# Attention stage: score tiles widened to two PSUM banks, transposition ring cut to three banks, one output accumulator, with the matching counters and instruction order

A Trainium2 kernel in raw Bass, reviewed for correctness before it was run.

## The reference

~~~python
import jax, jax.numpy as jnp
from jax import lax
import numpy as np
D_MODEL = 1024
BATCH = 1
SEQ = 2048
DEPTH = 2
CHUNK = 64
N_MIXERS = 2
N_ATTN_LAYERS = (DEPTH + 1) // 2
N_RNN_LAYERS = DEPTH // 2
ATTN_HEADS = 16
ATTN_HEAD_DIM = D_MODEL // ATTN_HEADS
ATTN_WIDTH = ATTN_HEADS * ATTN_HEAD_DIM
Q_BLOCK = 128
RNN_WIDTH = D_MODEL
RNN_BLOCK_WIDTH = 256
RNN_BLOCKS = RNN_WIDTH // RNN_BLOCK_WIDTH
CONV_WIDTH = 4
LRU_C = 8.0
DEEPNORM_ALPHA = (2.0 * DEPTH) ** 0.25
DEEPNORM_BETA = (8.0 * DEPTH) ** -0.25
LN_EPS = 1e-5
kernel_name = "fox_rglru_deepnorm_hybrid"
def layer_norm(x, g, b):
    xf = x.astype(jnp.float32)
    mu = jnp.mean(xf, axis=-1, keepdims=True)
    var = jnp.mean(jnp.square(xf - mu), axis=-1, keepdims=True)
    y = (xf - mu) * lax.rsqrt(var + LN_EPS) * g.astype(jnp.float32) + b.astype(jnp.float32)
    return y.astype(x.dtype)
def forgetting_attention(x, w_in, b_f, w_out):
    B, S, _ = x.shape
    H, Dh = ATTN_HEADS, ATTN_HEAD_DIM
    proj = jnp.einsum("bsd,de->bse", x, w_in)
    q, k, v, gate = jnp.split(proj[..., :4 * ATTN_WIDTH], 4, axis=-1)
    f_logit = proj[..., 4 * ATTN_WIDTH:].astype(jnp.float32) + b_f.astype(jnp.float32)
    cum = jnp.cumsum(jax.nn.log_sigmoid(f_logit), axis=1).transpose(0, 2, 1)
    def heads(t):
        return t.reshape(B, S, H, Dh).transpose(0, 2, 1, 3)
    q = heads(q) * (Dh ** -0.5)
    k = heads(k)
    v = heads(v)
    outs = []
    for blk in range(S // Q_BLOCK):
        q0 = blk * Q_BLOCK
        q1 = q0 + Q_BLOCK
        s = jnp.einsum("bhqd,bhkd->bhqk", q[:, :, q0:q1], k[:, :, :q1]).astype(jnp.float32)
        s = s + cum[:, :, q0:q1, None] - cum[:, :, None, :q1]
        causal = (q0 + jnp.arange(Q_BLOCK))[:, None] >= jnp.arange(q1)[None, :]
        p = jax.nn.softmax(jnp.where(causal, s, -jnp.inf), axis=-1)
        outs.append(jnp.einsum("bhqk,bhkd->bhqd", p.astype(v.dtype), v[:, :, :q1]))
    o = jnp.concatenate(outs, axis=2).transpose(0, 2, 1, 3).reshape(B, S, ATTN_WIDTH)
    return jnp.einsum("bse,ed->bsd", o * jax.nn.silu(gate), w_out)
def rglru_block(x, w_in, conv_w, conv_b, w_a, b_a, w_i, b_i, lam, w_out):
    B, S, _ = x.shape
    proj = jnp.einsum("bsd,de->bse", x, w_in)
    u, gate = jnp.split(proj, 2, axis=-1)
    u_pad = jnp.pad(u, ((0, 0), (CONV_WIDTH - 1, 0), (0, 0)))
    u = conv_b + sum(u_pad[:, tap:tap + S] * conv_w[tap] for tap in range(CONV_WIDTH))
    ub = u.reshape(B, S, RNN_BLOCKS, RNN_BLOCK_WIDTH)
    r = jax.nn.sigmoid(jnp.einsum("bsnc,ncd->bsnd", ub, w_a).reshape(B, S, RNN_WIDTH) + b_a)
    i = jax.nn.sigmoid(jnp.einsum("bsnc,ncd->bsnd", ub, w_i).reshape(B, S, RNN_WIDTH) + b_i)
    log_a = -LRU_C * r.astype(jnp.float32) * jax.nn.softplus(-lam.astype(jnp.float32))
    a = jnp.exp(log_a)
    bterm = jnp.sqrt(-jnp.expm1(2.0 * log_a)) * (i * u).astype(jnp.float32)
    def combine(left, right):
        a1, b1 = left
        a2, b2 = right
        return a1 * a2, a2 * b1 + b2
    _, h = lax.associative_scan(combine, (a, bterm), axis=1)
    y = h.astype(x.dtype) * jax.nn.silu(gate)
    return jnp.einsum("bse,ed->bsd", y, w_out)
def setup_inputs(seed: int = 0) -> dict:
    key = jax.random.key(seed)
    ks = jax.random.split(key, 16)
    nA, nR = N_ATTN_LAYERS, N_RNN_LAYERS
    f32 = jnp.float32
    x = jax.random.normal(ks[0], (BATCH, SEQ, D_MODEL), f32)
    ln_g = 1.0 + 0.02 * jax.random.normal(ks[1], (DEPTH, D_MODEL), f32)
    ln_b = 0.02 * jax.random.normal(ks[2], (DEPTH, D_MODEL), f32)
    attn_w_in = jax.random.normal(ks[3], (nA, D_MODEL, 4 * ATTN_WIDTH + ATTN_HEADS), f32) * D_MODEL ** -0.5
    attn_b_f = jax.random.uniform(ks[4], (nA, ATTN_HEADS), f32, 1.0, 4.0)
    attn_w_out = jax.random.normal(ks[5], (nA, ATTN_WIDTH, D_MODEL), f32) * (ATTN_WIDTH ** -0.5 * DEEPNORM_BETA)
    rnn_w_in = jax.random.normal(ks[6], (nR, D_MODEL, 2 * RNN_WIDTH), f32) * D_MODEL ** -0.5
    rnn_conv_w = jax.random.normal(ks[7], (nR, CONV_WIDTH, RNN_WIDTH), f32) * CONV_WIDTH ** -0.5
    rnn_conv_b = 0.02 * jax.random.normal(ks[8], (nR, RNN_WIDTH), f32)
    rnn_w_a = jax.random.normal(ks[9], (nR, RNN_BLOCKS, RNN_BLOCK_WIDTH, RNN_BLOCK_WIDTH), f32) * RNN_BLOCK_WIDTH ** -0.5
    rnn_b_a = 0.02 * jax.random.normal(ks[10], (nR, RNN_WIDTH), f32)
    rnn_w_i = jax.random.normal(ks[11], (nR, RNN_BLOCKS, RNN_BLOCK_WIDTH, RNN_BLOCK_WIDTH), f32) * RNN_BLOCK_WIDTH ** -0.5
    rnn_b_i = 0.02 * jax.random.normal(ks[12], (nR, RNN_WIDTH), f32)
    a0 = jax.random.uniform(ks[13], (nR, RNN_WIDTH), f32, 0.9, 0.999)
    rnn_lambda = jnp.log(a0) - jnp.log1p(-a0)
    rnn_w_out = jax.random.normal(ks[14], (nR, RNN_WIDTH, D_MODEL), f32) * (RNN_WIDTH ** -0.5 * DEEPNORM_BETA)
    return {
        "x": x, "ln_g": ln_g, "ln_b": ln_b,
        "attn_w_in": attn_w_in, "attn_b_f": attn_b_f, "attn_w_out": attn_w_out,
        "rnn_w_in": rnn_w_in, "rnn_conv_w": rnn_conv_w, "rnn_conv_b": rnn_conv_b,
        "rnn_w_a": rnn_w_a, "rnn_b_a": rnn_b_a, "rnn_w_i": rnn_w_i, "rnn_b_i": rnn_b_i,
        "rnn_lambda": rnn_lambda, "rnn_w_out": rnn_w_out,
    }
def reference(x, ln_g, ln_b, attn_w_in, attn_b_f, attn_w_out, rnn_w_in, rnn_conv_w,
              rnn_conv_b, rnn_w_a, rnn_b_a, rnn_w_i, rnn_b_i, rnn_lambda, rnn_w_out):
    for layer in range(DEPTH):
        idx = layer // N_MIXERS
        if layer % N_MIXERS == 0:
            h = forgetting_attention(x, attn_w_in[idx], attn_b_f[idx], attn_w_out[idx])
        else:
            h = rglru_block(x, rnn_w_in[idx], rnn_conv_w[idx], rnn_conv_b[idx],
                            rnn_w_a[idx], rnn_b_a[idx], rnn_w_i[idx], rnn_b_i[idx],
                            rnn_lambda[idx], rnn_w_out[idx])
        x = layer_norm(DEEPNORM_ALPHA * x + h, ln_g[layer], ln_b[layer])
    return x
_drawn_inputs = setup_inputs
def setup_inputs(seed=0):
    import zlib
    import numpy as np
    out = dict(_drawn_inputs(seed))
    spreads = {}
    factors = {'rnn_conv_b': 5.87, 'rnn_b_a': 64.0, 'rnn_b_i': 55.859}
    for name, (base, spread) in spreads.items():
        noise = np.random.default_rng([zlib.crc32(name.encode()), seed]).standard_normal(out[name].shape)
        drawn = base * np.exp(spread * noise) if base else spread * noise
        out[name] = __import__('jax').numpy.asarray(drawn.astype(out[name].dtype))
    for name, factor in factors.items():
        out[name] = (out[name] * factor).astype(out[name].dtype)
    return out
~~~

## The kernel before

This version passed the check below.

Parts that the change does not touch are left out, as marked.

~~~python
import itertools
from contextlib import ExitStack
import concourse.bass as bass
from concourse import mybir
P = 128
BANK = 512
ALU = mybir.AluOpType
ACT = mybir.ActivationFunctionType
F32 = mybir.dt.float32
F32R = mybir.dt.float32r
BF16 = mybir.dt.bfloat16
AX_X = mybir.AxisListType.X
HEADS = 16
HEAD_DIM = 64
CONV_WIDTH = 4
LRU_C = 8.0
LN_EPS = 1e-5
ALPHA = (2.0 * 2) ** 0.25
STRIP = 256
MASKED = 1e30
class Alloc:
    def __init__(self, nc, ctx, stage):
        self.nc, self.ctx, self.stage = nc, ctx, stage
    def sb(self, name, shape, dt=F32):
        return self.ctx.enter_context(self.nc.sbuf_tensor(f"{self.stage}_{name}", shape, dt))
    def ps(self, name, shape, dt=F32):
        return self.ctx.enter_context(self.nc.psum_tensor(f"{self.stage}_{name}", shape, dt))
    def sem(self, name):
        return self.nc.alloc_semaphore(f"{self.stage}_{name}")
def raw(ap):
    return ap.bitcast(F32)
HELD = {}
def project(nc, stage, x, w, groups, gate_bias=None, cum=None):
# ... lines 34 to 36 left out
    S, D = x.shape
    KC = D // P
    ST = S // P
    NS = S // BANK
    MT = STRIP // P
    TILES = MT * NS
    RING = 4
    EARLY = 2 * TILES
    w_v = w.rearrange("(c p) f -> p c f", p=P)
    strips = [(kind, col + j * STRIP, j, dst, g) for g, (kind, col, n, dst) in enumerate(groups) for j in range(n)]
    LAST = len(strips)
# ... lines 48 to 60 left out
    with ExitStack() as ctx:
# ... lines 62 to 104 left out
        def _(sp):
# ... lines 106 to 117 left out
            def store(t):
# ... lines 119 to 125 left out
                if kind == "split":
                    sp.dma_start(dst[:, j * STRIP + m * P:j * STRIP + (m + 1) * P, c * BANK:(c + 1) * BANK]
                                 .rearrange("t p s -> p t s"), raw(stg[:, s, :, :])).then_inc(stored[s], 16)
                elif kind == "rows":
                    hs = STRIP // HEAD_DIM
                    out = dst[q * 2 * P:(q + 1) * 2 * P, j * hs:(j + 1) * hs, :]
                    sp.dma_start(out.rearrange("(t p) h e -> p t (h e)", t=2),
                                 raw(stg[:, s, :, :])).then_inc(stored[s], 16)
                else:
                    sp.dma_start(dst[j * STRIP + m * P:j * STRIP + (m + 1) * P, c * BANK:(c + 1) * BANK],
                                 raw(stg[:, s, 0, :])).then_inc(stored[s], 16)
            for t in range(4):
                load_x(t)
# ... lines 139 to 163 left out
        def _(pool):
            nc.gpsimd.memset(ident[:, :], 0.0).then_inc(ident_ready, 1)
            pool.wait_ge(ident_ready, 1)
            nc.gpsimd.affine_select(out=ident[:, :], in_=ident[:, :], compare_op=ALU.not_equal, fill=1.0, base=0,
                                    pattern=[[-1, P]], channel_multiplier=1).then_inc(ident_ready, 1)
            nc.gpsimd.memset(raw(wf[:, :, :, :]), 0.0).then_inc(f_zero, 1)
            for n in range(NS):
                pool.wait_ge(f_dve, 6 * n + 7)
# ... lines 172 to 174 left out
        def _(pe):
            pe.wait_ge(ident_ready, 2)
            def turn(t):
                pe.wait_ge(*slot_sem(t))
                for b in range(2):
                    k = (2 * t + b) % 4
                    wait(pe, high_out, 2 * t + b - 3)
                    wait(pe, low_out, 2 * t + b - 3)
                    for c in range(4):
                        mm = nc.tensor.transpose(tps[k][:, c, :], slot(t)[:, (4 * b + c) * P:(4 * b + c + 1) * P],
                                                 ident[:, :])
                    mm.then_inc(x_turned, 1)
            def dot(out, lhs, rhs):
                for c in range(KC):
# ... lines 189 to 192 left out
            def forget_logits(n):
                pe.wait_ge(f_split, 2)
                dot(tps[n][:, :, :].rearrange("p a b -> p (a b)"), [lambda c, t=t: wf[:, t, c, :] for t in range(2)],
                    [lambda c, t=t: t[:, c, n * BANK:(n + 1) * BANK] for t in (xh, xl)]).then_inc(f_prod, 1)
            def product(t):
                strip, q = place(t)
# ... lines 199 to 202 left out
                if t < EARLY:
                    pe.wait_ge(high_out, 8 * (q % NS) + 8)
                    pe.wait_ge(low_out, 8 * (q % NS) + 8)
                wait(pe, evac_h, t - RING + 1)
# ... lines 207 to 214 left out
                else:
                    mm = dot(psum[t % RING][:, :],
                             [lambda c, t=t: t[:, u, c, m * P:(m + 1) * P] for t in (wh, wl)],
                             [lambda c, t=t: t[:, c, c0:c0 + BANK] for t in (xh, xl)])
                mm.then_inc(products, 1)
            for t in range(4):
                turn(t)
# ... lines 222 to 240 left out
        def _(act):
            def high(t):
                for b in range(2):
                    act.wait_ge(x_turned, 2 * t + b + 1)
                    nc.scalar.activation(xh[:, 4 * b:4 * b + 4, t * P:(t + 1) * P], tps[(2 * t + b) % 4][:, :, :],
                                         ACT.Copy).then_inc(high_out, 1)
            def evacuate(t):
                kind, _, _, _, g = strips[place(t)[0]]
# ... lines 249 to 253 left out
                out = halves(kind, s)[0] if split_in(kind) else raw(stg[:, s, 0, :])
                nc.scalar.activation(out, source(kind, s), func, scale=scale).then_inc(evac_h, 1)
            def softplus(n):
                if n == 0:
                    act.wait_ge(f_in, 32)
                    for k in range(NS):
                        act.wait_ge(f_prod, k + 1)
                        nc.scalar.activation(fz[k], tps[k][0:HEADS, :, :].rearrange("p a b -> p (a b)"), ACT.Identity,
                                             bias=bf[:, :]).then_inc(f_read, 1)
                    act.wait_ge(f_read, NS)
                else:
                    act.wait_ge(f_scan, n)
                nc.scalar.activation(fe, fz[n], ACT.Abs).then_inc(f_act, 1)
                act.wait_ge(f_act, 3 * n + 1)
                nc.scalar.activation(fe, fe, ACT.Exp, scale=-1.0).then_inc(f_act, 1)
                act.wait_ge(f_act, 3 * n + 2)
                nc.scalar.activation(fe, fe, ACT.Ln, bias=1.0).then_inc(f_act, 1)
            act.wait_ge(ident_ready, 2)
            nc.scalar.activation(warm[:, :], ident[:, 0:1], ACT.Copy)
# ... lines 273 to 286 left out
        def _(dve):
            def low(t):
                for b in range(2):
                    dve.wait_ge(high_out, 2 * t + b + 1)
                    at = (slice(None), slice(4 * b, 4 * b + 4), slice(t * P, (t + 1) * P))
                    nc.vector.tensor_tensor(xl[at], tps[(2 * t + b) % 4][:, :, :], raw(xh[at]), ALU.subtract)\
# ... lines 293 to 304 left out
            def take_low(t):
# ... lines 306 to 312 left out
                if scale != 1.0:
                    nc.vector.scalar_tensor_tensor(out=lo, in0=source(kind, s), scalar=scale, in1=raw(hi),
                                                   op0=ALU.mult, op1=ALU.subtract).then_inc(evac_l, 1)
                else:
                    nc.vector.tensor_tensor(lo, source(kind, s), raw(hi), ALU.subtract).then_inc(evac_l, 1)
            def split_forget():
                dve.wait_ge(f_in, 32)
# ... lines 320 to 324 left out
            def forget_sums(n):
                dve.wait_ge(f_act, 3 * n + 3)
                nc.vector.scalar_tensor_tensor(out=fe, in0=fz[n], scalar=0.0, in1=fe, op0=ALU.min,
                                               op1=ALU.subtract).then_inc(f_dve, 1)
                if n:
                    nc.vector.tensor_copy(last[:, 0:1], fcum[:, BANK - 1:BANK]).then_inc(f_dve, 1)
# ... lines 331 to 337 left out
                dve.wait_ge(f_dve, 6 * n + 5)
                nc.vector.tensor_tensor(f_out[n][1], fcum, f_out[n][0], ALU.subtract).then_inc(f_dve, 1)
                dve.wait_ge(f_dve, 6 * n + 6)
                nc.vector.tensor_scalar(f_out[n][3], f_out[n][1], -1.0, None, ALU.mult).then_inc(f_dve, 1)
# ... lines 342 to 366 left out
def wait(engine, sem, value):
    if not isinstance(value, int) or value > 0:
        engine.wait_ge(sem, value)
def alternate(m, n, lag=0):
    return sorted([(0, j) for j in range(m)] + [(1, j) for j in range(n)], key=lambda x: (x[1] + lag * x[0], x[0]))
def attend(nc, stage, qs, ks, vs, gs, cum, ys):
    S = qs.shape[2]
    D = qs.shape[1]
    QT = S // P
    GT = QT // 2
    GW = 2 * P
    STEPS = 2 * QT
    GROUPS = 2 * GT
    PAIRS = D // HEAD_DIM // 2
    PB = BANK // P
    n_chunks = [(s % QT) // PB + 1 for s in range(STEPS)]
    first = [sum(n_chunks[:s]) for s in range(STEPS)]
    CH = sum(n_chunks)
    ROWS = 4
    TURN_LAG = 3
    SKIP = 3
    SB, TB = 2, 4
    HG = GT // 2
    LAG = 4
    AR = LAG + 2
    ALL = GROUPS * PAIRS
    assert CH % SB == 0 and CH % TB == 0 and GROUPS % 4 == 0
    def chunks_before(it, s):
        return it * CH + first[s] if s >= 0 else it * CH - CH + first[s + STEPS]
    def width(s, j):
        return min(BANK, (s % QT + 1) * P - j * BANK)
    with ExitStack() as ctx:
        a = Alloc(nc, ctx, stage)
        q1, q2, k1, k2, val, probs, ph, pl = ({} for _ in range(8))
        def rows(t, name, k, dt=F32R):
            t[k] = a.sb(f"{name}{k}", [P, S], dt)
        def values(k):
            val[k] = a.sb(f"val{k}", [P, QT, P], F32R)
        def turned_rows(t, name, k):
# ... lines 406 to 422 left out
        for k in range(2, ROWS):
            rows(probs, "probs", k, F32)
        gate = a.sb("gate", [HEAD_DIM, 4, GW])
        low_sum = a.sb("low_sum", [HEAD_DIM, 2, GW])
        scale = a.sb("scale", [HEAD_DIM, 2, HG, GW])
        att = a.sb("att", [HEAD_DIM, AR, GW])
        y = a.sb("y", [HEAD_DIM, GW])
        yh = a.sb("yh", [HEAD_DIM, 2, GW], F32R)
        yl = a.sb("yl", [HEAD_DIM, 2, GW], F32R)
        least = a.sb("least", [P, ROWS, PB])
        den = a.sb("den", [P, 2, 2 * HG])
        rden = a.sb("rden", [P, 2, 2 * HG])
        rden_rows = a.sb("rden_rows", [2 * HG, 2, P])
        ident = a.sb("ident", [P, P])
        mask = a.sb("mask", [P, BANK])
        sps = [a.ps(f"sps{i}", [P, BANK]) for i in range(SB)]
        tps = [a.ps(f"tps{i}", [P, PB, P]) for i in range(TB)]
        ops = [a.ps(f"ops{i}", [P, 2, GW]) for i in range(2)]
        inverse_sums = nc.dram_tensor("inverse_sums", (2, HG * GW), F32, kind="Internal").ap()
        def result(n):
            if n < ALL - LAG:
                return yh[:, n % 2, :], yl[:, n % 2, :]
            return scale[:, n // HG % 2, n % HG, :].bitcast(F32R), gate[:, n % 4, :].bitcast(F32R)
        waited = a.sem("waited")
        const_ready = a.sem("const_ready")
        ones_ready = a.sem("ones_ready")
        head_loaded = [a.sem(f"head_loaded{i}") for i in range(2)]
# ... lines 450 to 471 left out
        def sync(sp, behind):
            def head_rows(h):
                return slice(h * HEAD_DIM, (h + 1) * HEAD_DIM) if isinstance(h, int) else bass.ds(h * HEAD_DIM, HEAD_DIM)
            def load_first_head():
                lo, hi, A = slice(0, HEAD_DIM), slice(HEAD_DIM, P), HEAD_DIM
                for c in range(S // BANK):
                    at = slice(c * BANK, (c + 1) * BANK)
                    for dst, src in ((q1[0][lo, at], qs[0, lo, at]), (k1[0][lo, at], ks[0, lo, at]),
                                     (q1[0][hi, at], qs[0, lo, at]), (k1[0][hi, at], ks[1, lo, at]),
                                     (q2[0][lo, at], qs[1, lo, at]), (k2[0][lo, at], ks[0, lo, at])):
                        sp.dma_start(raw(dst), src).then_inc(first_rows[c], 16)
                    if c == 0:
                        sp.wait_ge(ones_ready, 2)
# ... lines 485 to 487 left out
                    sp.dma_start(raw(val[0][:, c * PB:(c + 1) * PB, :]),
                                 vs[at, 0:1, :].rearrange("(t p) h e -> p t (h e)", p=P)).then_inc(first_val[c], 16)
                    if c == 0:
                        load_gate(0)
                        load_gate(1)
            def load_head(it, hp):
                h = 2 * it + hp
                rows = head_rows(h)
                one = bass.ds(h, 1) if not isinstance(h, int) else slice(h, h + 1)
                wait(sp, scored, chunks_before(it, QT * (hp + 1)) - CH if hp == 0 else it * CH)
                wait(sp, weighed, it * GROUPS - GT if hp == 0 else it * GROUPS)
                sp.sem_inc(waited, 1)
                lo, hi = slice(0, HEAD_DIM), slice(HEAD_DIM, P)
                A = HEAD_DIM
                for n, (dst, src) in enumerate(((q1[hp][lo, :], qs[0, rows, :]), (q1[hp][hi, :], qs[0, rows, :]),
                                 (k1[hp][lo, :], ks[0, rows, :]), (k1[hp][hi, :], ks[1, rows, :]),
                                 (q2[hp][lo, :], qs[1, rows, :]), (k2[hp][lo, :], ks[0, rows, :]),
                                 (q2[hp][A + 2:A + 4, :], cum[2:4, one, :].rearrange("k h s -> (k h) s")),
                                 (k2[hp][A:A + 2, :], cum[0:2, one, :].rearrange("k h s -> (k h) s")))):
                    if n == 6 and hp and isinstance(it, int) and it == 0:
                        sp.wait_ge(ones_ready, 4)
                    sp.dma_start(raw(dst), src).then_inc(head_loaded[hp], 16)
                sp.dma_start(raw(val[hp][:, :, :]), vs[:, one, :].rearrange("(t p) h e -> p t (h e)", p=P))\
                    .then_inc(val_loaded[hp], 16)
            def load_gate(n):
                h, c = n // GT, n % GT * GW
                wait(sp, gated, 2 * (n - 3))
                sp.dma_start(gate[:, n % 4, :], gs[head_rows(h), c:c + GW]).then_inc(gate_loaded[n % 4], 16)
            def store_rden(f):
                sp.wait_ge(rden_out, f + 1)
                sp.dma_start(inverse_sums[f % 2].rearrange("(e p) -> e p", p=P), rden_rows[:, f % 2, :])\
                    .then_inc(rden_stored, 16)
            def load_scale(f):
                wait(sp, gated, 2 * HG * (f - 1))
                sp.wait_ge(rden_stored, 16 * (f + 1))
                sp.dma_start(scale[:, f % 2, :, :].rearrange("p g s -> p (g s)"),
                             inverse_sums[f % 2].partition_broadcast(HEAD_DIM)).then_inc(scale_loaded[f % 2], 16)
            def store_y(n):
                h, c = n // GT, n % GT * GW
                sp.wait_ge(y_ready, n + 1)
                for l, t in enumerate(result(n)):
                    sp.dma_start(ys[l, head_rows(h), c:c + GW], raw(t)).then_inc(y_stored[n % 2], 16)
            load_first_head()
            load_head(0, 1)
# ... lines 532 to 548 left out
                    load_head(ahead // GROUPS, 1)
                if ahead % GROUPS == GT and ahead // GROUPS + 1 < PAIRS:
                    load_head(ahead // GROUPS + 1, 0)
        def gpsimd(pool):
            for t in (ident, mask):
                nc.gpsimd.memset(t[:, :], 0.0).then_inc(const_ready, 1)
            pool.wait_ge(const_ready, 2)
            nc.gpsimd.affine_select(out=ident[:, :], in_=ident[:, :], compare_op=ALU.not_equal, fill=1.0, base=0,
                                    pattern=[[-1, P]], channel_multiplier=1).then_inc(const_ready, 1)
            nc.gpsimd.affine_select(out=mask[:, BANK - P:], in_=mask[:, BANK - P:], compare_op=ALU.is_ge, fill=MASKED,
                                    base=0, pattern=[[-1, P]], channel_multiplier=1).then_inc(const_ready, 1)
            def add_halves(n):
                pool.wait_ge(moved, 2 * n + 2)
                nc.gpsimd.tensor_tensor(att[:, n % AR, :], att[:, n % AR, :], low_sum[:, n % 2, :], ALU.add)\
                    .then_inc(summed, 1)
            def finish(n):
                b, f = n % 2, n // HG
                pool.wait_ge(gate_loaded[n % 4], 16 * (n // 4 + 1))
                pool.wait_ge(scale_loaded[f % 2], 16 * (f // 2 + 1))
# ... lines 568 to 572 left out
                wait(pool, y_ready, n)
                nc.gpsimd.tensor_tensor(yh[:, b, :], att[:, n % AR, :], gate[:, n % 4, :], ALU.mult).then_inc(gated, 1)
                nc.gpsimd.tensor_tensor(y[:, :], att[:, n % AR, :], gate[:, n % 4, :], ALU.mult).then_inc(gated, 1)
                wait(pool, gated, 2 * n + 2)
                nc.gpsimd.tensor_tensor(yl[:, b, :], y[:, :], raw(yh[:, b, :]), ALU.subtract).then_inc(y_ready, 1)
            for n in range(ALL):
                add_halves(n)
                if n >= LAG:
                    finish(n - LAG)
        def tensor(pe):
            pe.wait_ge(const_ready, 4)
            def score(it, s, j):
                hp, i = s // QT, s % QT
                if isinstance(it, int) and it == 0 and hp == 0:
                    if i % PB == 0 and j == 0:
                        pe.wait_ge(first_rows[i // PB], 128)
                elif i == 0 and j == 0:
                    wait(pe, head_loaded[hp], 128 * (it + hp))
                c = first[s] + j
                w = width(s, j)
                out = sps[c % SB][:, 0:w]
                wait(pe, scores_out, it * CH + c - SB + 1)
                keys = slice(j * BANK, j * BANK + w)
                K = HEAD_DIM + 4
                nc.tensor.matmul(out, q1[hp][:, i * P:(i + 1) * P], k1[hp][:, keys], start=True, stop=False)
                nc.tensor.matmul(out, q2[hp][0:K, i * P:(i + 1) * P], k2[hp][0:K, keys], start=False, stop=True)\
                    .then_inc(scored, 1)
            def turn(it, s, j):
                if j == 0:
                    wait(pe, probs_ready, it * STEPS + s + 1)
                c = first[s] + j
                wait(pe, low_out, it * CH + c - TB + 1)
                for k in range(width(s, j) // P):
                    t0 = (j * PB + k) * P
                    mm = nc.tensor.transpose(tps[c % TB][:, k, :], probs[s % ROWS][:, t0:t0 + P], ident[:, :])
                mm.then_inc(turned, 1)
            def weigh(it, g, lo, hi):
                hp, gh, b = g // GT, g % GT, g % 2
                KT = 2 * gh + 2
                if lo == 0:
                    if isinstance(it, int) and it == 0 and hp == 0:
                        if gh % 2 == 0:
                            pe.wait_ge(first_val[gh // 2], 16)
                    elif gh == 0:
                        wait(pe, val_loaded[hp], 16 * (it + hp))
                    wait(pe, low_out, it * CH + first[2 * g + 1] + n_chunks[2 * g + 1])
                    wait(pe, moved, 2 * (it * GROUPS + g - 1))
                    if g % HG == 0:
                        wait(pe, rden_out, (it * GROUPS + g) // HG)
                for kt in range(lo, hi):
                    c0 = P if kt == KT - 1 else 0
                    for t in (ph, pl):
                        mm = nc.tensor.matmul(ops[b][:, 0, c0:GW], val[hp][:, kt, :], t[b][:, kt, c0:GW],
                                              start=(kt == 0 and t is ph), stop=(kt == KT - 1 and t is pl))
                if hi == KT:
                    mm.then_inc(weighed, 1)
                    if g % HG == HG - 2:
                        f = (it * GROUPS + g) // HG
                        wait(pe, rden_ready, f + 1)
                        nc.tensor.transpose(ops[b][0:2 * HG, 1, 0:P], rden[:, f % 2, :], ident[:, :]).then_inc(rden_turned, 1)
            def step(it, s, begun):
                t_it, t_s = (it, s - TURN_LAG) if s >= TURN_LAG else (it - 1, s - TURN_LAG + STEPS)
                g = (s - TURN_LAG - 2) // 2
                w_it, w_g = (it, g) if g >= 0 else (it - 1, g + GROUPS)
                turning = (s >= TURN_LAG or begun) and t_s < STEPS
                weighing = (g >= 0 or begun) and w_g < GROUPS
                KT = 2 * (w_g % GT) + 2
                lo, hi = (0, KT // 2) if (s - TURN_LAG) % 2 == 0 else (KT // 2, KT)
                scoring = s < STEPS
# ... lines 642 to 658 left out
            for it in range(1, PAIRS):
                for s in range(STEPS):
                    step(it, s, True)
            for s in range(STEPS, STEPS + 2 + TURN_LAG):
                step(PAIRS - 1, s, True)
        def scalar(act, beside):
            def exps(it, s):
                i, g = s % QT, s // 2
                w = (i + 1) * P
                wait(act, scores_out, it * CH + first[s] + n_chunks[s])
                f = (it * GROUPS + g) // HG
                wait(act, rden_ready, f - 1)
                nc.scalar.activation(probs[s % ROWS][:, 0:w], probs[s % ROWS][:, 0:w], ACT.Exp,
                                     bias=least[:, s % ROWS, n_chunks[s] - 1:n_chunks[s]], scale=-1.0,
                                     accum_out=den[:, f % 2, s % (2 * HG):s % (2 * HG) + 1]).then_inc(probs_ready, 1)
            def high(it, s, j):
                i, g = s % QT, s // 2
                if j == 0:
                    wait(act, weighed, it * GROUPS + g - 1)
                c, n = first[s] + j, width(s, j) // P
                wait(act, turned, it * CH + c + 1)
                nc.scalar.activation(ph[g % 2][:, j * PB:j * PB + n, i % 2 * P:(i % 2 + 1) * P],
                                     tps[c % TB][:, 0:n, :], ACT.Copy).then_inc(high_out, 1)
            def move(it, g):
                n, b = it * GROUPS + g, g % 2
                act.wait_ge(weighed, n + 1)
                if n % HG == HG - 2:
                    f = n // HG
                    act.wait_ge(rden_turned, f + 1)
                    wait(act, rden_stored, 16 * (f - 1))
                    nc.scalar.activation(rden_rows[:, f % 2, :], ops[b][0:2 * HG, 1, 0:P], ACT.Copy).then_inc(rden_out, 1)
                wait(act, summed, n - 1)
                wait(act, gated, 2 * (n - AR + 1))
                nc.scalar.activation(att[:, n % AR, :], ops[b][0:HEAD_DIM, 0, :], ACT.Copy).then_inc(moved, 1)
                nc.scalar.activation(low_sum[:, b, :], ops[b][HEAD_DIM:P, 0, :], ACT.Copy).then_inc(moved, 1)
            def step(it, s, begun):
                def at(d, run):
                    n = s - d
                    if n >= 0 and n < STEPS:
                        run(it, n)
                    elif n < 0 and begun:
                        run(it - 1, n + STEPS)
                at(TURN_LAG, lambda t, n: [high(t, n, j) for j in range(n_chunks[n])])
                at(1, exps)
                if (s - TURN_LAG) % 2 == 0:
                    at(TURN_LAG + 3, lambda t, n: move(t, n // 2))
            for s in range(STEPS):
                step(0, s, False)
            for it in range(1, PAIRS):
                for s in range(STEPS):
                    step(it, s, True)
                    if it == PAIRS - 1:
                        beside(s)
            for s in range(STEPS, STEPS + 3 + TURN_LAG):
                step(PAIRS - 1, s, False)
        def vector(dve, beside):
            for hp in range(2):
                for t in (q2[hp], k2[hp]):
                    nc.vector.memset(raw(t[HEAD_DIM:HEAD_DIM + 4, :]), 1.0).then_inc(ones_ready, 1)
            dve.wait_ge(const_ready, 4)
            def take(it, s, j):
                if j == 0:
                    wait(dve, turned, chunks_before(it, s - ROWS + 1))
                c, w = first[s] + j, width(s, j)
                wait(dve, scored, it * CH + c + 1)
                if j:
                    wait(dve, scores_out, it * CH + c)
                out, scores, found = probs[s % ROWS][:, j * BANK:j * BANK + w], sps[c % SB][:, 0:w], least[:, s % ROWS, j:j + 1]
                before = least[:, s % ROWS, j - 1:j] if j else None
                if j + 1 == n_chunks[s]:
                    nc.vector.tensor_tensor_reduce(out, scores, mask[:, BANK - w:], 1.0, before if j else 3 * MASKED,
                                                   ALU.add, ALU.min, found).then_inc(scores_out, 1)
                else:
                    nc.vector.tensor_scalar(out, scores, 1.0, before, ALU.mult, ALU.min, accum_out=found)\
                        .then_inc(scores_out, 1)
            def low(it, s, j):
                i, g = s % QT, s // 2
                c, n = first[s] + j, width(s, j) // P
                wait(dve, high_out, it * CH + c + 1)
                at = (slice(None), slice(j * PB, j * PB + n), slice(i % 2 * P, (i % 2 + 1) * P))
                nc.vector.tensor_tensor(pl[g % 2][at], tps[c % TB][:, 0:n, :], raw(ph[g % 2][at]), ALU.subtract)\
                    .then_inc(low_out, 1)
            def invert(it, g):
                f = (it * GROUPS + g) // HG
                if g % HG == HG - 1:
                    wait(dve, probs_ready, it * STEPS + 2 * g + 2)
                    wait(dve, rden_turned, f - 1)
                    nc.vector.reciprocal(rden[:, f % 2, :], den[:, f % 2, :]).then_inc(rden_ready, 1)
            def finish(n):
                f = n // HG
# ... lines 749 to 755 left out
                high_, low_ = result(n)
                nc.vector.tensor_tensor(high_, att[:, n % AR, :], gate[:, n % 4, :], ALU.mult).then_inc(gated, 1)
                nc.vector.tensor_tensor(y[:, :], att[:, n % AR, :], gate[:, n % 4, :], ALU.mult).then_inc(gated, 1)
                dve.wait_ge(gated, 2 * n + 2)
                nc.vector.tensor_tensor(low_, y[:, :], raw(high_), ALU.subtract).then_inc(y_ready, 1)
            def step(it, s, begun):
                def at(d, run):
                    n = s - d
                    if n >= 0 and n < STEPS:
                        run(it, n)
                    elif n < 0 and begun:
                        run(it - 1, n + STEPS)
                t_it, t_s = (it, s - TURN_LAG) if s >= TURN_LAG else (it - 1, s - TURN_LAG + STEPS)
                turning = (s >= TURN_LAG or begun) and t_s < STEPS
                scores_now = n_chunks[s] if s < STEPS else 0
                turns = n_chunks[t_s] if turning else 0
                for k, (second, j) in enumerate(alternate(scores_now, turns, 1)):
                    if k == 1 and s % 2 == 1:
                        at(2, lambda t, n: invert(t, n // 2))
                    if second:
                        low(t_it, t_s, j)
                    else:
                        take(it, s, j)
            for s in range(STEPS):
                step(0, s, False)
            for it in range(1, PAIRS):
                for s in range(STEPS):
                    step(it, s, True)
                    if it == PAIRS - 1:
                        beside(s)
            for s in range(STEPS, STEPS + 3 + TURN_LAG):
                step(PAIRS - 1, s, False)
            for n in range(ALL - LAG, ALL):
                finish(n)
        HELD["attend"] = {
            "programs": (sync, gpsimd, tensor, scalar, vector),
            "scored": lambda e: e.wait_ge(scored, (PAIRS - 1) * CH + first[QT]),
            "last_scored": lambda e: e.wait_ge(scored, PAIRS * CH),
            "weighed": lambda e, n: e.wait_ge(weighed, n),
            "turned": lambda e: e.wait_ge(turned, PAIRS * CH),
            "scores_out": lambda e: e.wait_ge(scores_out, PAIRS * CH),
            "low_out": lambda e: e.wait_ge(low_out, PAIRS * CH),
            "moved": lambda e: (e.wait_ge(moved, 2 * ALL), e.wait_ge(rden_out, ALL // HG)),
            "stored": lambda e, n: [e.wait_ge(y_stored[b], 32 * ((n - b) // 2 + 1)) for b in range(2)],
            "groups": ALL, "half": GT,
        }
def merge(nc, stage, ys, w_out, x, ln_g, ln_b, out):
    HELD["merge"] = (ys, w_out, x, ln_g, ln_b)
def recur(nc, stage, us, gs, conv_w, conv_b, w_a, b_a, w_i, b_i, lam, w_out, x1, ln_g, ln_b, out):
    w_in = HELD.pop("w_in")
# ... lines 806 to 808 left out
    GROUPS = at["groups"]
    S, D = x1.shape
    ys1 = nc.dram_tensor("y_gated", (2, D, S), F32, kind="Internal").ap()
    KC, ST = D // P, S // P
    NC = S // BANK
    BLOCKS = w_a.shape[0]
    CT = 2
    STEPS = BLOCKS * NC
    STRIPS = 4 * BLOCKS
    TILES = STRIPS * NC
    RING = 4
    HALO = CONV_WIDTH - 1
    NPAR = CONV_WIDTH + 4
    KT = D // P
    EARLY = 2 * NC
    LATE = TILES - 2 * NC
    DH = D // BANK
    YW = 2 * P
    WP = 4
    CP = KC // WP
    KEPT = ST // 2
# ... lines 830 to 867 left out
    with ExitStack() as ctx:
# ... lines 869 to 913 left out
        def gps(k, t):
            return banks[2 + k][:, t, :]
        def tps(k):
            return gps(k // 2, k % 2).rearrange("p (c t) -> p c t", c=4)
        def m_psum(r, n):
# ... lines 919 to 990 left out
        def _(sp):
            def load_y(r, j):
                if r == 0 and j >= 6:
                    sp.wait_ge(m_products, 2 * (j - 2) + 2)
                if r == 1:
# ... lines 996 to 998 left out
                    else:
                        sp.wait_ge(m_products, ST + 2 * (j - 4) + 2)
                sp.dma_start(raw(m_rows(r, j)), m_y[r][:, :, :, j * YW:(j + 1) * YW]).then_inc(y_loaded[j % 4], 16)
            def load_residual(r, n):
                sp.dma_start(residual(r, n), m_x[r][n * P:(n + 1) * P, :]).then_inc(r_loaded[n % RING], 16)
# ... lines 1004 to 1042 left out
            def store_y(n):
                for k, y in enumerate((yh, yl)):
                    sp.wait_ge(y_split, 2 * n + 1 + k)
                    sp.dma_start(y_v[k, :, features(n), positions(n)], raw(y)).then_inc(y_stored, 16)
            def load_first_weights(c):
                sp.dma_start(m_block(0, xl_raw, c), m_w[0][:, c, :].rearrange("p (h d) -> p h d", h=DH))\
# ... lines 1049 to 1170 left out
        def _(pool):
            def scale_rows(r, n):
                m = ST * r + n
                pool.wait_ge(normed, m + 1)
                nc.gpsimd.tensor_tensor(residual(r, n), residual(r, n), gain[:, :], ALU.mult).then_inc(gained, 1)
                pool.wait_ge(gained, m + 1)
                nc.gpsimd.tensor_tensor(residual(r, n), residual(r, n), shift[:, :], ALU.add).then_inc(shifted, 1)
            at_gpsimd(pool)
            nc.gpsimd.memset(ident[:, :], 0.0).then_inc(const_ready, 1)
            pool.wait_ge(const_ready, 1)
            nc.gpsimd.affine_select(out=ident[:, :], in_=ident[:, :], compare_op=ALU.not_equal, fill=1.0, base=0,
# ... lines 1182 to 1186 left out
            for j in range(BLOCKS):
                wait(pool, convolved, j * NC * HALO * CT)
                nc.gpsimd.memset(u[:, :, 0:HALO], 0.0).then_inc(clear, 1)
            pool.wait_ge(p_loaded, 64)
            for n in range(ST - 1):
                scale_rows(1, n)
        @block.tensor
        def _(pe):
# ... lines 1195 to 1201 left out
            def merge_tile(r, n):
                j = n // 2
                pe.wait_ge(y_loaded[j % 4], 16 * (j // 4 + (1 if r or j % 4 >= 2 else 0) + (r * (1 if j % 4 < 2 else 2))))
                if r == 0:
                    pe.wait_ge(summed, (n - 4 if n < 6 else n - 2) + 1)
# ... lines 1207 to 1210 left out
                if r and n == ST - 1:
                    for h in range(DH):
                        for c in range(KC):
                            mm = part(r, n, c, (h,))
                        mm.then_inc(m_products, 1)
                    return
                for c in range(KC):
                    if r and n == 0:
                        pe.wait_ge(m_split, KC + c + 1)
                    mm = part(r, n, c)
                mm.then_inc(m_products, 1)
            def turn(t):
                if KEPT <= t < KEPT + RING:
# ... lines 1224 to 1228 left out
                for b in range(2):
                    k = (2 * t + b) % 4
                    wait(pe, high_out, 2 * t + b - 3)
                    wait(pe, low_out, 2 * t + b - 3)
                    for c in range(4):
                        mm = nc.tensor.transpose(tps(k)[:, c, :], src[:, (4 * b + c) * P:(4 * b + c + 1) * P], ident[:, :])
                    mm.then_inc(x_turned, 1)
            def project_tile(t):
                strip, c = place(t)
# ... lines 1238 to 1301 left out
        TAP, CB, BA, BI, LAM = 0, CONV_WIDTH, CONV_WIDTH + 1, CONV_WIDTH + 2, CONV_WIDTH + 3
        T_ABS, T_EXP, T_ONE, T_LN, T_DIFF, T_SAME, T_REC, T_SP = range(8)
# ... lines 1304 to 1406 left out
        def _(dve):
# ... lines 1408 to 1412 left out
            T = lambda k: tiny[:, k, :]
# ... lines 1414 to 1604 left out
_INS = ["x", "ln_g", "ln_b", "attn_w_in", "attn_b_f", "attn_w_out", "rnn_w_in", "rnn_conv_w", "rnn_conv_b",
        "rnn_w_a", "rnn_b_a", "rnn_w_i", "rnn_b_i", "rnn_lambda", "rnn_w_out"]
def build(nc, t, out):
    _, S, D = t["x"].shape
    x = t["x"].rearrange("b s d -> (b s) d")
    out = out.rearrange("b s d -> (b s) d")
    def dram(name, shape):
        return nc.dram_tensor(name, shape, F32, kind="Internal").ap()
# ... lines 1613 to 1625 left out
def kernel(**inputs):
# ... lines 1627 to 1632 left out
    for name in _INS:
        v = _np.ascontiguousarray(inputs[name])
        arrays[f"in_{name}"] = v
        args[name] = nc.dram_tensor(f"in_{name}", v.shape, _mybir.dt.from_np(v.dtype), kind="ExternalInput").ap()
    out = nc.dram_tensor("out", inputs["x"].shape, F32, kind="ExternalOutput").ap()
# ... lines 1638 to 1641 left out
~~~

## The change

The vector engine now takes scores 1024 columns at a time instead of 512, so each query tile needs at most two mask-and-minimum instructions instead of four and pays the fixed cost per instruction less often. To make room in PSUM, each score buffer becomes two banks, the transposed-probability ring shrinks from four banks to three, and the two output accumulators become one. The `scored` and `scores_out` semaphores now count wide pieces (`CW` per head pair), while `turned`, `high_out` and `low_out` still count 512-column chunks. The scalar engine empties the accumulator at the head of its step so that the next group can start.

~~~diff
--- before.py
+++ after.py
@@ -384,16 +384,23 @@
     CH = sum(n_chunks)
     ROWS = 4
     TURN_LAG = 3
     SKIP = 3
-    SB, TB = 2, 4
+    SB, TB = 2, 3
+    WB = 2 * PB
+    WIDE = 2 * BANK
+    n_wide = [(s % QT) // WB + 1 for s in range(STEPS)]
+    first_wide = [sum(n_wide[:s]) for s in range(STEPS)]
+    CW = sum(n_wide)
     HG = GT // 2
     LAG = 4
     AR = LAG + 2
     ALL = GROUPS * PAIRS
-    assert CH % SB == 0 and CH % TB == 0 and GROUPS % 4 == 0
+    assert CW % SB == 0 and GROUPS % 4 == 0
     def chunks_before(it, s):
         return it * CH + first[s] if s >= 0 else it * CH - CH + first[s + STEPS]
+    def wide_width(s, j):
+        return min(WIDE, (s % QT + 1) * P - j * WIDE)
     def width(s, j):
         return min(BANK, (s % QT + 1) * P - j * BANK)
     with ExitStack() as ctx:
         a = Alloc(nc, ctx, stage)
@@ -428,17 +435,17 @@
         att = a.sb("att", [HEAD_DIM, AR, GW])
         y = a.sb("y", [HEAD_DIM, GW])
         yh = a.sb("yh", [HEAD_DIM, 2, GW], F32R)
         yl = a.sb("yl", [HEAD_DIM, 2, GW], F32R)
-        least = a.sb("least", [P, ROWS, PB])
+        least = a.sb("least", [P, ROWS, 2])
         den = a.sb("den", [P, 2, 2 * HG])
         rden = a.sb("rden", [P, 2, 2 * HG])
         rden_rows = a.sb("rden_rows", [2 * HG, 2, P])
         ident = a.sb("ident", [P, P])
-        mask = a.sb("mask", [P, BANK])
-        sps = [a.ps(f"sps{i}", [P, BANK]) for i in range(SB)]
+        mask = a.sb("mask", [P, WIDE])
+        sps = [a.ps(f"sps{i}", [P, 2, BANK]) for i in range(SB)]
         tps = [a.ps(f"tps{i}", [P, PB, P]) for i in range(TB)]
-        ops = [a.ps(f"ops{i}", [P, 2, GW]) for i in range(2)]
+        ops = a.ps("ops", [P, 2, GW])
         inverse_sums = nc.dram_tensor("inverse_sums", (2, HG * GW), F32, kind="Internal").ap()
         def result(n):
             if n < ALL - LAG:
                 return yh[:, n % 2, :], yl[:, n % 2, :]
@@ -493,9 +500,9 @@
             def load_head(it, hp):
                 h = 2 * it + hp
                 rows = head_rows(h)
                 one = bass.ds(h, 1) if not isinstance(h, int) else slice(h, h + 1)
-                wait(sp, scored, chunks_before(it, QT * (hp + 1)) - CH if hp == 0 else it * CH)
+                wait(sp, scored, (it - 1) * CW + first_wide[QT] if hp == 0 else it * CW)
                 wait(sp, weighed, it * GROUPS - GT if hp == 0 else it * GROUPS)
                 sp.sem_inc(waited, 1)
                 lo, hi = slice(0, HEAD_DIM), slice(HEAD_DIM, P)
                 A = HEAD_DIM
@@ -554,9 +561,9 @@
                 nc.gpsimd.memset(t[:, :], 0.0).then_inc(const_ready, 1)
             pool.wait_ge(const_ready, 2)
             nc.gpsimd.affine_select(out=ident[:, :], in_=ident[:, :], compare_op=ALU.not_equal, fill=1.0, base=0,
                                     pattern=[[-1, P]], channel_multiplier=1).then_inc(const_ready, 1)
-            nc.gpsimd.affine_select(out=mask[:, BANK - P:], in_=mask[:, BANK - P:], compare_op=ALU.is_ge, fill=MASKED,
+            nc.gpsimd.affine_select(out=mask[:, WIDE - P:], in_=mask[:, WIDE - P:], compare_op=ALU.is_ge, fill=MASKED,
                                     base=0, pattern=[[-1, P]], channel_multiplier=1).then_inc(const_ready, 1)
             def add_halves(n):
                 pool.wait_ge(moved, 2 * n + 2)
                 nc.gpsimd.tensor_tensor(att[:, n % AR, :], att[:, n % AR, :], low_sum[:, n % 2, :], ALU.add)\
@@ -587,25 +594,26 @@
                     if i % PB == 0 and j == 0:
                         pe.wait_ge(first_rows[i // PB], 128)
                 elif i == 0 and j == 0:
                     wait(pe, head_loaded[hp], 128 * (it + hp))
-                c = first[s] + j
-                w = width(s, j)
-                out = sps[c % SB][:, 0:w]
-                wait(pe, scores_out, it * CH + c - SB + 1)
+                w, k = width(s, j), it * CW + first_wide[s] + j // 2
+                out = sps[k % SB][:, j % 2, 0:w]
+                if j % 2 == 0:
+                    wait(pe, scores_out, k - SB + 1)
                 keys = slice(j * BANK, j * BANK + w)
                 K = HEAD_DIM + 4
                 nc.tensor.matmul(out, q1[hp][:, i * P:(i + 1) * P], k1[hp][:, keys], start=True, stop=False)
-                nc.tensor.matmul(out, q2[hp][0:K, i * P:(i + 1) * P], k2[hp][0:K, keys], start=False, stop=True)\
-                    .then_inc(scored, 1)
+                mm = nc.tensor.matmul(out, q2[hp][0:K, i * P:(i + 1) * P], k2[hp][0:K, keys], start=False, stop=True)
+                if j % 2 or j + 1 == n_chunks[s]:
+                    mm.then_inc(scored, 1)
             def turn(it, s, j):
                 if j == 0:
                     wait(pe, probs_ready, it * STEPS + s + 1)
                 c = first[s] + j
                 wait(pe, low_out, it * CH + c - TB + 1)
                 for k in range(width(s, j) // P):
                     t0 = (j * PB + k) * P
-                    mm = nc.tensor.transpose(tps[c % TB][:, k, :], probs[s % ROWS][:, t0:t0 + P], ident[:, :])
+                    mm = nc.tensor.transpose(tps[(it * CH + c) % TB][:, k, :], probs[s % ROWS][:, t0:t0 + P], ident[:, :])
                 mm.then_inc(turned, 1)
             def weigh(it, g, lo, hi):
                 hp, gh, b = g // GT, g % GT, g % 2
                 KT = 2 * gh + 2
@@ -615,22 +623,22 @@
                             pe.wait_ge(first_val[gh // 2], 16)
                     elif gh == 0:
                         wait(pe, val_loaded[hp], 16 * (it + hp))
                     wait(pe, low_out, it * CH + first[2 * g + 1] + n_chunks[2 * g + 1])
-                    wait(pe, moved, 2 * (it * GROUPS + g - 1))
-                    if g % HG == 0:
-                        wait(pe, rden_out, (it * GROUPS + g) // HG)
+                    wait(pe, moved, 2 * (it * GROUPS + g))
+                    if g % HG == HG - 1:
+                        wait(pe, rden_out, (it * GROUPS + g) // HG + 1)
                 for kt in range(lo, hi):
                     c0 = P if kt == KT - 1 else 0
                     for t in (ph, pl):
-                        mm = nc.tensor.matmul(ops[b][:, 0, c0:GW], val[hp][:, kt, :], t[b][:, kt, c0:GW],
+                        mm = nc.tensor.matmul(ops[:, 0, c0:GW], val[hp][:, kt, :], t[b][:, kt, c0:GW],
                                               start=(kt == 0 and t is ph), stop=(kt == KT - 1 and t is pl))
                 if hi == KT:
                     mm.then_inc(weighed, 1)
                     if g % HG == HG - 2:
                         f = (it * GROUPS + g) // HG
                         wait(pe, rden_ready, f + 1)
-                        nc.tensor.transpose(ops[b][0:2 * HG, 1, 0:P], rden[:, f % 2, :], ident[:, :]).then_inc(rden_turned, 1)
+                        nc.tensor.transpose(ops[0:2 * HG, 1, 0:P], rden[:, f % 2, :], ident[:, :]).then_inc(rden_turned, 1)
             def step(it, s, begun):
                 t_it, t_s = (it, s - TURN_LAG) if s >= TURN_LAG else (it - 1, s - TURN_LAG + STEPS)
                 g = (s - TURN_LAG - 2) // 2
                 w_it, w_g = (it, g) if g >= 0 else (it - 1, g + GROUPS)
@@ -664,45 +672,45 @@
         def scalar(act, beside):
             def exps(it, s):
                 i, g = s % QT, s // 2
                 w = (i + 1) * P
-                wait(act, scores_out, it * CH + first[s] + n_chunks[s])
+                wait(act, scores_out, it * CW + first_wide[s] + n_wide[s])
                 f = (it * GROUPS + g) // HG
                 wait(act, rden_ready, f - 1)
                 nc.scalar.activation(probs[s % ROWS][:, 0:w], probs[s % ROWS][:, 0:w], ACT.Exp,
-                                     bias=least[:, s % ROWS, n_chunks[s] - 1:n_chunks[s]], scale=-1.0,
+                                     bias=least[:, s % ROWS, n_wide[s] - 1:n_wide[s]], scale=-1.0,
                                      accum_out=den[:, f % 2, s % (2 * HG):s % (2 * HG) + 1]).then_inc(probs_ready, 1)
             def high(it, s, j):
                 i, g = s % QT, s // 2
                 if j == 0:
                     wait(act, weighed, it * GROUPS + g - 1)
                 c, n = first[s] + j, width(s, j) // P
                 wait(act, turned, it * CH + c + 1)
                 nc.scalar.activation(ph[g % 2][:, j * PB:j * PB + n, i % 2 * P:(i % 2 + 1) * P],
-                                     tps[c % TB][:, 0:n, :], ACT.Copy).then_inc(high_out, 1)
+                                     tps[(it * CH + c) % TB][:, 0:n, :], ACT.Copy).then_inc(high_out, 1)
             def move(it, g):
                 n, b = it * GROUPS + g, g % 2
                 act.wait_ge(weighed, n + 1)
                 if n % HG == HG - 2:
                     f = n // HG
                     act.wait_ge(rden_turned, f + 1)
                     wait(act, rden_stored, 16 * (f - 1))
-                    nc.scalar.activation(rden_rows[:, f % 2, :], ops[b][0:2 * HG, 1, 0:P], ACT.Copy).then_inc(rden_out, 1)
+                    nc.scalar.activation(rden_rows[:, f % 2, :], ops[0:2 * HG, 1, 0:P], ACT.Copy).then_inc(rden_out, 1)
                 wait(act, summed, n - 1)
                 wait(act, gated, 2 * (n - AR + 1))
-                nc.scalar.activation(att[:, n % AR, :], ops[b][0:HEAD_DIM, 0, :], ACT.Copy).then_inc(moved, 1)
-                nc.scalar.activation(low_sum[:, b, :], ops[b][HEAD_DIM:P, 0, :], ACT.Copy).then_inc(moved, 1)
+                nc.scalar.activation(att[:, n % AR, :], ops[0:HEAD_DIM, 0, :], ACT.Copy).then_inc(moved, 1)
+                nc.scalar.activation(low_sum[:, b, :], ops[HEAD_DIM:P, 0, :], ACT.Copy).then_inc(moved, 1)
             def step(it, s, begun):
                 def at(d, run):
                     n = s - d
                     if n >= 0 and n < STEPS:
                         run(it, n)
                     elif n < 0 and begun:
                         run(it - 1, n + STEPS)
+                if (s - TURN_LAG) % 2 == 0:
+                    at(TURN_LAG + 3, lambda t, n: move(t, n // 2))
                 at(TURN_LAG, lambda t, n: [high(t, n, j) for j in range(n_chunks[n])])
                 at(1, exps)
-                if (s - TURN_LAG) % 2 == 0:
-                    at(TURN_LAG + 3, lambda t, n: move(t, n // 2))
             for s in range(STEPS):
                 step(0, s, False)
             for it in range(1, PAIRS):
                 for s in range(STEPS):
@@ -718,16 +726,17 @@
             dve.wait_ge(const_ready, 4)
             def take(it, s, j):
                 if j == 0:
                     wait(dve, turned, chunks_before(it, s - ROWS + 1))
-                c, w = first[s] + j, width(s, j)
-                wait(dve, scored, it * CH + c + 1)
+                k, w = it * CW + first_wide[s] + j, wide_width(s, j)
+                dve.wait_ge(scored, k + 1)
                 if j:
-                    wait(dve, scores_out, it * CH + c)
-                out, scores, found = probs[s % ROWS][:, j * BANK:j * BANK + w], sps[c % SB][:, 0:w], least[:, s % ROWS, j:j + 1]
+                    wait(dve, scores_out, k)
+                scores = sps[k % SB][:, :, :].rearrange("p a b -> p (a b)")[:, 0:w]
+                out, found = probs[s % ROWS][:, j * WIDE:j * WIDE + w], least[:, s % ROWS, j:j + 1]
                 before = least[:, s % ROWS, j - 1:j] if j else None
-                if j + 1 == n_chunks[s]:
-                    nc.vector.tensor_tensor_reduce(out, scores, mask[:, BANK - w:], 1.0, before if j else 3 * MASKED,
+                if j + 1 == n_wide[s]:
+                    nc.vector.tensor_tensor_reduce(out, scores, mask[:, WIDE - w:], 1.0, before if j else 3 * MASKED,
                                                    ALU.add, ALU.min, found).then_inc(scores_out, 1)
                 else:
                     nc.vector.tensor_scalar(out, scores, 1.0, before, ALU.mult, ALU.min, accum_out=found)\
                         .then_inc(scores_out, 1)
@@ -735,9 +744,9 @@
                 i, g = s % QT, s // 2
                 c, n = first[s] + j, width(s, j) // P
                 wait(dve, high_out, it * CH + c + 1)
                 at = (slice(None), slice(j * PB, j * PB + n), slice(i % 2 * P, (i % 2 + 1) * P))
-                nc.vector.tensor_tensor(pl[g % 2][at], tps[c % TB][:, 0:n, :], raw(ph[g % 2][at]), ALU.subtract)\
+                nc.vector.tensor_tensor(pl[g % 2][at], tps[(it * CH + c) % TB][:, 0:n, :], raw(ph[g % 2][at]), ALU.subtract)\
                     .then_inc(low_out, 1)
             def invert(it, g):
                 f = (it * GROUPS + g) // HG
                 if g % HG == HG - 1:
@@ -768,9 +777,10 @@
                 t_it, t_s = (it, s - TURN_LAG) if s >= TURN_LAG else (it - 1, s - TURN_LAG + STEPS)
                 turning = (s >= TURN_LAG or begun) and t_s < STEPS
                 scores_now = n_chunks[s] if s < STEPS else 0
                 turns = n_chunks[t_s] if turning else 0
-                for k, (second, j) in enumerate(alternate(scores_now, turns, 1)):
+                takes = [(min(2 * j + 1, scores_now - 1), 0, j) for j in range(n_wide[s] if scores_now else 0)]
+                for k, (_, second, j) in enumerate(sorted(takes + [(j + 1, 1, j) for j in range(turns)])):
                     if k == 1 and s % 2 == 1:
                         at(2, lambda t, n: invert(t, n // 2))
                     if second:
                         low(t_it, t_s, j)
@@ -788,13 +798,13 @@
             for n in range(ALL - LAG, ALL):
                 finish(n)
         HELD["attend"] = {
             "programs": (sync, gpsimd, tensor, scalar, vector),
-            "scored": lambda e: e.wait_ge(scored, (PAIRS - 1) * CH + first[QT]),
-            "last_scored": lambda e: e.wait_ge(scored, PAIRS * CH),
+            "scored": lambda e: e.wait_ge(scored, (PAIRS - 1) * CW + first_wide[QT]),
+            "last_scored": lambda e: e.wait_ge(scored, PAIRS * CW),
             "weighed": lambda e, n: e.wait_ge(weighed, n),
             "turned": lambda e: e.wait_ge(turned, PAIRS * CH),
-            "scores_out": lambda e: e.wait_ge(scores_out, PAIRS * CH),
+            "scores_out": lambda e: e.wait_ge(scores_out, PAIRS * CW),
             "low_out": lambda e: e.wait_ge(low_out, PAIRS * CH),
             "moved": lambda e: (e.wait_ge(moved, 2 * ALL), e.wait_ge(rden_out, ALL // HG)),
             "stored": lambda e, n: [e.wait_ge(y_stored[b], 32 * ((n - b) // 2 + 1)) for b in range(2)],
             "groups": ALL, "half": GT,
~~~

## The check

The check is the build for the chip, then a run in the instruction-level simulator with its race detector on. The run must end, and the outputs must be finite and agree with the reference within bounds. The ways it can end:

A. it passes
B. a data race: two accesses to the same memory (SBUF, PSUM or DRAM) that nothing orders, a PSUM bank conflict among them
C. a semaphore race: a wait that different increments can meet, or an increment or clear that is not ordered with a wait and can change what the wait sees
D. deadlock or hang: instructions wait on each other for ever, whether the build finds the cycle, the simulator stops, or the run times out
E. NaN or inf turns up in an output or on the way
F. wrong values: finite, but they differ from the reference by more than the check allows
G. a read of memory that was never written or still holds another tile's data, or an access out of bounds
H. the build refuses the kernel: no space, an operand or instruction that the hardware rules do not allow, or a check of the builder such as low-precision accumulation
I. the chip stops the program with an error

## The review, before the run

Numbers: `QT`=16, `STEPS`=32, `GROUPS`=16, `CH`=80, `CW`=48, `HG`=4.

**PSUM budget.** `sps` takes 2×2 banks, `tps` 3 and `ops` 1, which is exactly 8. Each matmul writes `sps[k % SB][:, j % 2, 0:w]`, which stays inside one bank. Only the vector engine reads across two banks.

**Score ring.** The PE waits `scores_out >= k-1` at even `j`, so take `k-2` has finished before either half is rewritten. `scored` rises at odd `j` or at the last chunk. For 1, 2, 3 and 4 chunks that gives 1, 1, 2 and 2 increments, which equals `n_wide`. `take` waits `scored >= k+1`. The second take waits `scores_out >= k` before it reads `least`. `exps` waits for every wide piece of its step. Safe.

**Widths.** For i=8 the chunks are 512, 512 and 128; the wide pieces are 1024 and 128. `mask[:, WIDE - w:]` always ends on the diagonal block. No unwritten PSUM column is read. `least` needs two columns and has two.

**Transposition ring.** 80 is not a multiple of 3, so the slot must follow the global chunk number. `turn`, `high` and `low` all use `(it * CH + c) % TB`. The wait `low_out >= it*CH + c - TB + 1` frees the chunk three back.

**Single accumulator.** `weigh(g)` waits `moved >= 2*(it*GROUPS + g)`, so both copies of group g-1 are done. The reciprocal transpose lands in the same bank after group 4f+2. `move` waits `rden_turned` before it reads there. Group 4f+3 waits `rden_out >= f+1`, so ACT never reads the bank while PE writes it. Accumulation restarts with `start=True` over all 256 columns.

**Deadlock over the accumulator.** PE step 2g+5 needs `move(g-1)`, which now opens ACT step 2g+5. It needs `weighed` from PE step 2g+4, and every earlier ACT item needs only PE steps up to 2g+4. Had `move` stayed behind `high`, a mid-step `weigh` could have closed a cycle.

**Deadlock over the vector order.** With four chunks on both sides the order is take0, low0, low1, take1, low2, low3. `low(j)` needs scores up to j+1 only. `turn(3)` needs low0, hence scores 0 and 1. That holds if PE issues scores ahead of or alternating with turns; its loop is not shown.

`invert` still comes second in odd steps. The list has at least two entries whenever an inversion is due, the tail step 33 included (four lows). `rden_ready` is produced in DVE step 2g+5, before PE step 2g+6 waits for it.

**Sync engine.** Both `load_head` waits name the same events in the new unit. Making `weigh` depend on the immediately preceding move costs one group of slack. `AR`=6 and the two-deep `yh` ring still leave several groups.

**Handover.** The `scored`, `last_scored` and `scores_out` hooks use `CW`. The later stage's banks look like two-bank pairs, `banks[2 + k][:, t, :]`. Former `tps` banks 2 and 3 are now score banks, and `low_out` follows the last take transitively. Bank 6 is now `tps`, and `moved` covers it.

**SBUF space.** From the visible uses, rows, values, probabilities and halves come to about 176 KiB. The rest brings the total to roughly 206.7 KiB with the 4 KiB mask. The Trainium skill's SBUF page gives about 208 KiB usable, so it should fit.

**Least trusted place.** `mask` grows 2 KiB at the end of the allocation. The fused later stage reuses these addresses, and its layout is not shown. A parameter loaded early past the old end would race with `mask`.

**Numerics.** The minimum is regrouped only; the exponent and accumulation are unchanged.

Chances: A 75%, B 8%, C 1%, D 7%, E 1%, F 3%, G 1%, H 4%, I 0%.

Forecast: A

## The result

The version passed the check. It also gave the right result on a Trainium2 chip.

## Which parts matter

Each of these was run through the same check:

- the change without its part at lines 681 to 704 (from `tps[c % TB][:, 0:n, :], ACT.Copy).then_inc(high_out, 1)`) of the kernel before: was refused by the build ("IndexError: too many indices for AP: access pattern is 2-dimensional, but 3 were indexed /   line 712, in step: at(TURN_LAG + 3, lambda t, n: move(t, n // 2)) /   line 706, in at: run(it, n)")
- the change without its part at lines 722 to 796 (from `c, w = first[s] + j, width(s, j)`) of the kernel before: was refused by the build ("IndexError: slice (Some(0), Some(128), None) for dimension 1 is out of range [0, 2] for [128, 2, 512] /   line 1554, in _: at_vector(dve, beside) /   line 788, in vector: step(0, s, False)")

## Why

The change passed the check and gave the right result on a Trainium2 chip. The explanation below is read from the code.

**What the partial runs decide.** Both stopped in the build. With the old `move` and `high`, the build reported "IndexError: too many indices for AP: access pattern is 2-dimensional, but 3 were indexed": `ops` is now one tensor, so `ops[b]` drops an axis. With the old vector part, the slice 0 to 128 fell outside dimension 1 of `[128, 2, 512]`. They show that the parts must agree on tensor shape. They say nothing on ordering or counting, so the slips named below are not run.

**Counts in two units.** The score semaphores now count wide pieces: `CW` is 48 per head pair, against `CH` of 80 chunks. `if j % 2 or j + 1 == n_chunks[s]` gives 1, 1, 2, 2 increments of `scored` for 1 to 4 chunks, which equals `n_wide`. `take` adds one to `scores_out` per piece. Each wait on them that is shown moved with them, the hooks included. With 8 pairs both semaphores end at 384. A hook left at `PAIRS * CH` would wait for 640 and never be met.

**Score buffers.** Piece k goes to `sps[k % SB]`. `wait(pe, scores_out, k - SB + 1)` lets PE write only after the take of piece k-2. Both halves are complete before `scored` rises, so the vector engine's two-bank read does not meet a PE write.

**Ring of three.** 80 leaves remainder 2 when divided by 3, so the slot cannot come from the number within one pair. All three users take `(it * CH + c) % TB`. Global chunk 80 uses slot 2, which chunk 77 held, and the wait `low_out >= 78` covers exactly chunks 0 to 77. Plain `c % TB` would have put chunk 80 in slot 0, still owned by chunk 78, which that wait does not cover.

**One accumulator.** `wait(pe, moved, 2 * (it * GROUPS + g))` holds group g until both copies of group g-1 are out. Keeping the old `- 1` would let PE write the bank while the scalar engine reads it. The reciprocal transpose shares the bank. `move` waits for `rden_turned` before reading, and its copy to `rden_rows` comes before the two copies that raise `moved`. The next group, with `g % HG == HG - 1`, waits for `rden_out` as well.

**Scalar order.** PE first reaches group g in step 2g+5. The holder, `move(g-1)`, is in scalar step 2g+5 and is now its first item. It needs `weighed` from PE step 2g+4, and earlier scalar items need PE only up to that step. In the old order `high` came first in that scalar step and waits for turns of PE step 2g+5. Were any of those turns behind the start of `weigh` in PE's order, PE would wait for `move`, and `move` would stand behind a `high` waiting for PE. PE's order within a step is in lines left out, so whether the old order would hang is not settled.

**Vector order.** Four chunks on both sides give take0, low0, low1, take1, low2, low3. `take(j)` comes no earlier than the place of its last chunk. The second entry, where `invert` hangs, exists in every odd step that has an inversion due.

**Not settled.** The later stage reuses this memory under lines left out. The pass covers the one program built, not each argument alone.

## On a chip

The Trainium skill's PSUM page says that two engines in one bank and quadrant at once raise an error and can return wrong data, and that the chip does not stall them, so the waits alone keep PE off `ops` and `sps` while they are read. The run on a Trainium2 chip gave the right result; whether every timing the chip can show was met there rests on nothing shown.

## The review in hindsight

The forecast A was right. The deciding step was the count under "Deadlock over the accumulator": `move(g-1)` opens scalar step 2g+5 and needs PE only up to step 2g+4. The transposition ring was closed the same way, by seeing that 80 is not a multiple of 3 and that all three users carry the global chunk number.

Two points rested on lines left out and were marked as such: the order of scores and turns on PE, and the layout of the later stage that reuses the address range of `mask`. The pass shows no fault at either point in this version.

One detail can be added, and it is no fault of the review: it names the wait `rden_out >= f+1` among what keeps PE off the bank, which is true. In `move` the copy to `rden_rows` already stands before the two copies that raise `moved`, and the same group waits on `moved`, so that order was largely given twice.

## What to carry to other kernels

When a semaphore changes its unit, list every wait on it, the hooks handed to a later stage included, and compare the final count with the largest value waited for. When a ring length stops dividing the count per outer trip and the waits count globally, check that the slot follows the global number in every writer and reader. When two buffers become one, check that the wait names the immediately preceding user, and that the engine which frees the buffer does so before any work that needs the waiting engine's current step.
